# A change to a kernel

A Trainium2 kernel in Tile for eight cores. Each change is traced through the code before it is run; then its result is given, and at the end why.

## The reference

~~~python
import jax, jax.numpy as jnp
from jax import lax
import numpy as np
D_MODEL = 1024
BATCH = 1
SEQ = 2048
DEPTH = 1
DEC_BATCH = 1
DEC_SEQ = 1024
PAST_LEN = 128
MIX_WIDTH = D_MODEL
FOURIER_WIDTH = MIX_WIDTH // 2
FOURIER_GROUP_DIM = 128
FOURIER_GROUPS = FOURIER_WIDTH // FOURIER_GROUP_DIM
SGU_WIDTH = MIX_WIDTH - FOURIER_WIDTH
SGU_HEAD_DIM = 128
SGU_HEADS = SGU_WIDTH // SGU_HEAD_DIM
CHUNK = 128
IN_COLS = FOURIER_WIDTH + 2 * SGU_WIDTH
D_FF = 2816
CONV_WIDTH = 3
EPS = 1e-6
kernel_name = "fnet_gmlp_hybrid_encoder"
def _rmsnorm(x, g):
    xf = x.astype(jnp.float32)
    y = xf * lax.rsqrt(jnp.mean(xf * xf, axis=-1, keepdims=True) + EPS)
    return (y * g.astype(jnp.float32)).astype(x.dtype)
def _token_mixer(h, w_in, sgu_norm, w_spatial, b_spatial, w_out):
    b, s, _ = h.shape
    z = h @ w_in
    zf = z[..., :FOURIER_WIDTH].reshape(b, s, FOURIER_GROUPS, FOURIER_GROUP_DIM)
    f = jnp.fft.fft2(zf.astype(jnp.float32), axes=(1, 3), norm="ortho").real
    f = f.astype(h.dtype).reshape(b, s, FOURIER_WIDTH)
    zs = jax.nn.gelu(z[..., FOURIER_WIDTH:])
    u = zs[..., :SGU_WIDTH]
    v = zs[..., SGU_WIDTH:].reshape(b, s, SGU_HEADS, SGU_HEAD_DIM)
    v = _rmsnorm(v, sgu_norm)
    v = v.reshape(b, s // CHUNK, CHUNK, SGU_HEADS, SGU_HEAD_DIM)
    sv = jnp.einsum('hpq,bnqhc->bnphc', w_spatial, v) + b_spatial.T[None, None, :, :, None]
    g = u * sv.reshape(b, s, SGU_WIDTH)
    return jnp.concatenate([f, g], axis=-1) @ w_out
def _channel_mixer(h, w_up, conv_w, conv_b, w_down):
    a = h @ w_up
    ap = jnp.pad(a, ((0, 0), (1, 1), (0, 0)))
    a = ap[:, :-2] * conv_w[0] + ap[:, 1:-1] * conv_w[1] + ap[:, 2:] * conv_w[2] + conv_b
    gate, up = a[..., :D_FF], a[..., D_FF:]
    return (jax.nn.gelu(gate) * up) @ w_down
def _trunk(x, pre_mix_norm, w_in, sgu_norm, w_spatial, b_spatial, w_out, post_mix_norm,
           pre_ffn_norm, w_up, conv_w, conv_b, w_down, post_ffn_norm):
    for l in range(DEPTH):
        m = _token_mixer(_rmsnorm(x, pre_mix_norm[l]), w_in[l], sgu_norm[l],
                         w_spatial[l], b_spatial[l], w_out[l])
        x = x + _rmsnorm(m, post_mix_norm[l])
        c = _channel_mixer(_rmsnorm(x, pre_ffn_norm[l]), w_up[l], conv_w[l], conv_b[l], w_down[l])
        x = x + _rmsnorm(c, post_ffn_norm[l])
    return x
def setup_float32(seed: int = 0) -> dict:
    key = jax.random.key(0)
    ks = jax.random.split(key, 16)
    f32 = jnp.float32
    nrm = lambda k, shp, sc: jax.random.normal(k, shp, f32) * sc
    gain = lambda k, shp: 1.0 + 0.05 * jax.random.normal(k, shp, f32)
    return {
        "x_prompt": jax.random.normal(ks[0], (BATCH, SEQ, D_MODEL), f32),
        "x_sample": jax.random.normal(ks[1], (DEC_BATCH, DEC_SEQ, D_MODEL), f32),
        "pre_mix_norm": gain(ks[2], (DEPTH, D_MODEL)),
        "w_in": nrm(ks[3], (DEPTH, D_MODEL, IN_COLS), D_MODEL ** -0.5),
        "sgu_norm": gain(ks[4], (DEPTH, SGU_HEADS, SGU_HEAD_DIM)),
        "w_spatial": nrm(ks[5], (DEPTH, SGU_HEADS, CHUNK, CHUNK), CHUNK ** -0.5),
        "b_spatial": nrm(ks[6], (DEPTH, SGU_HEADS, CHUNK), 0.02),
        "w_out": nrm(ks[7], (DEPTH, MIX_WIDTH, D_MODEL), MIX_WIDTH ** -0.5),
        "post_mix_norm": gain(ks[8], (DEPTH, D_MODEL)),
        "pre_ffn_norm": gain(ks[9], (DEPTH, D_MODEL)),
        "w_up": nrm(ks[10], (DEPTH, D_MODEL, 2 * D_FF), D_MODEL ** -0.5),
        "conv_w": nrm(ks[11], (DEPTH, CONV_WIDTH, 2 * D_FF), CONV_WIDTH ** -0.5),
        "conv_b": nrm(ks[12], (DEPTH, 2 * D_FF), 0.02),
        "w_down": nrm(ks[13], (DEPTH, D_FF, D_MODEL), D_FF ** -0.5),
        "post_ffn_norm": gain(ks[14], (DEPTH, D_MODEL)),
    }
def reference_float32(x_prompt, x_sample, pre_mix_norm, w_in, sgu_norm, w_spatial, b_spatial, w_out,
              post_mix_norm, pre_ffn_norm, w_up, conv_w, conv_b, w_down, post_ffn_norm):
    y_prompt = _trunk(x_prompt, pre_mix_norm, w_in, sgu_norm, w_spatial, b_spatial, w_out,
                      post_mix_norm, pre_ffn_norm, w_up, conv_w, conv_b, w_down, post_ffn_norm)
    y_sample = _trunk(x_sample, pre_mix_norm, w_in, sgu_norm, w_spatial, b_spatial, w_out,
                      post_mix_norm, pre_ffn_norm, w_up, conv_w, conv_b, w_down, post_ffn_norm)
    return (y_prompt, y_sample)
_drawn_inputs = setup_float32
def setup_float32(seed=0):
    import zlib
    import numpy as np
    out = dict(_drawn_inputs(seed))
    spreads = {}
    factors = {'b_spatial': 4.877, 'conv_b': 3.523}
    for name, (base, spread) in spreads.items():
        noise = np.random.default_rng([zlib.crc32(name.encode()), seed]).standard_normal(out[name].shape)
        drawn = base * np.exp(spread * noise) if base else spread * noise
        out[name] = __import__('jax').numpy.asarray(drawn.astype(out[name].dtype))
    for name, factor in factors.items():
        out[name] = (out[name] * factor).astype(out[name].dtype)
    return out
def setup_inputs():
    return {k: jnp.asarray(v).astype(jnp.bfloat16) for k, v in setup_float32(0).items()}
def reference(**inputs):
    out = reference_float32(**{k: v.astype(jnp.float32) for k, v in inputs.items()})
    return jax.tree.map(lambda v: v.astype(jnp.bfloat16), out)
~~~

## The kernel

This version passes the check below. Lines that stand in the diff are not repeated here, as marked.

~~~python
import ml_dtypes
import numpy as np
import concourse.bass as bass
import concourse.tile as tile
from concourse import mybir
BF = mybir.dt.bfloat16
F32 = mybir.dt.float32
ALU = mybir.AluOpType
ACTF = mybir.ActivationFunctionType
AX = mybir.AxisListType
GROUPS = [list(range(8))]
D = 1024
FF = 2816
NT = FF // 128
EPS = 1e-6
def input_shard_spec():
    return {}
def _tables():
    c = np.arange(128)
    d = np.arange(64)
    ta = np.cos(2 * np.pi * np.outer(c, d) / 128) / np.sqrt(128)
    t64 = np.cos(np.pi * c)[:, None] / np.sqrt(128)
    tb = np.sin(2 * np.pi * np.outer(c, np.arange(1, 64)) / 128) / np.sqrt(128)
    tch = np.concatenate([ta, t64, tb], axis=1)
    out = np.zeros((8, 128, 2, 8, 257), np.float64)
    p = np.arange(128)
    for i in range(8):
        kp = 128 * i + np.arange(129)
        ks = 128 * i + np.arange(128)
        for r in range(8):
            tp = 128 * r + 1 + p
            ang = 2 * np.pi * ((tp[:, None] * kp[None, :]) % 2048) / 2048
            w = np.where(tp == 1024, 0.5, 1.0)[:, None] / np.sqrt(2048)
            out[i, :, 0, r, :129] = np.cos(ang) * w
            out[i, :, 1, r, :129] = -np.sin(ang) * w
            ts = 128 * r + p
            ang = 2 * np.pi * ((ts[:, None] * ks[None, :]) % 1024) / 1024
            out[i, :, 0, r, 129:] = np.cos(ang) / np.sqrt(1024)
# ... lines 39 to 93 stand in the diff
            in_=tab_d[bass.ds(pid, 1), :, :].rearrange("o p f -> (o p) f"),
# ... lines 95 to 108 stand in the diff
            nc.sync.dma_start(out=wo_f[p0 : p0 + 64, ct, :], in_=wo[b : b + 64, :])
            nc.sync.dma_start(out=wo_r[p0 + 1 : p0 + 64, ct, :], in_=drev[g, 1:64, :])
        nc.sync.dma_start(
            out=wo_f[0:4, 2, :], in_=wo[0:512, :].rearrange("(g d) n -> g d n", g=4)[:, 64, :]
        )
        for g, d0, n, ct, p0 in ((0, 1, 63, 2, 4), (1, 1, 61, 2, 67), (1, 62, 2, 3, 0), (2, 1, 63, 3, 2), (3, 1, 63, 3, 65)):
# ... lines 115 to 127 stand in the diff
            r = work.tile([128, 4], F32, name="rstd", tag="rstd", bufs=8)
            nc.gpsimd.tensor_tensor(r[:rows_, :n], e[:rows_, :n], nhalf[:rows_, :n], ALU.pow)
            return r
        def meansq(src, rows_=128):
            junk = work.tile([128, D], BF, name="junk", tag="junk", bufs=2)
            ms = work.tile([128, 1], F32, name="ms", tag="ms", bufs=8)
# ... lines 134 to 186 stand in the diff
            inc = cc.remote_dma_broadcast_einops(
# ... lines 188 to 194 stand in the diff
        nc.tensor.transpose(ptv[:, 4, :4], srow[:], idn[:4, :4])
# ... lines 196 to 227 stand in the diff
            for ul in range(2):
                h = 2 * up + ul
                for k in range(8):
                    nc.tensor.matmul(
                        pu[:, ul, 0:384], lhsT=w_in[:, k, 512 + h * 128 : 640 + h * 128], rhs=hT[:, k, 0:384],
                        start=(k == 0), stop=(k == 7),
                    )
                nc.scalar.activation(uT[:, h, :], pu[:, ul, 0:384], ACTF.Gelu_apprx_tanh)
        gT = epool.tile([128, 4, 384], BF, name="gT")
        for h in range(4):
            ps = small()
            for c in range(3):
# ... lines 240 to 246 stand in the diff
            )
            nc.vector.tensor_tensor(gT[:, h, :], t[:].rearrange("p c q -> p (c q)"), uT[:, h, :], ALU.mult)
        for ct in range(4):
# ... lines 250 to 331 stand in the diff
        hmid = hall[:, 1:9, :]
        with tc.collective(replica_groups=GROUPS, shared_outs=[hmid], sems=1) as cc:
            inc = cc.remote_dma_broadcast_einops(
# ... lines 335 to 411 stand in the diff
~~~

## The check

Each version is built for the chip and then run in the instruction-level simulator with its race detector on. The run must end, and the outputs must be finite and agree with the reference within bounds. A version can fail by a data race, a semaphore race, a deadlock, NaN or inf, wrong values, a read of memory that it has not written, or a refusal by the build. The simulator fills memory that was never written with NaN and refuses most reads of bytes that still belong to an earlier tile. Tile gives a tile its slot at its first write; tiles of one tag take their slots in the order in which the code first writes them, while other ready work may be reordered; a deadlock over slots is found when the kernel is built. The race detector takes semaphore waits and drains, with what follows from them, as order. Queue order serves between TensorE's matmuls and transposes, except in the row-tile case below; on another engine it does not order a compute instruction's write after an earlier compute instruction's read, whatever the distance. It also counts as data races, when nothing orders them, two engines on one PSUM bank and 32-partition quadrant, reads included; two matmuls from different row tiles of one tiling mode into one bank and quadrant; and two Pool instructions in which different Q7 cores both read or both write the same 16 partitions, the cores being counted from each operand's start partition. A wait on an engine's compute instruction covers its earlier compute instructions. Most reads of SBUF or PSUM bytes last written under another tensor's name are refused, padding included.

## Change 1, to the kernel above

~~~diff
--- before.py
+++ after.py
@@ -39,55 +39,65 @@
             out[i, :, 1, r, 129:] = -np.sin(ang) / np.sqrt(1024)
     bf = ml_dtypes.bfloat16
     return tch.astype(bf), out.reshape(8, 128, 2 * 8 * 257).astype(bf)
-CB, CS, CA = 0, 1, 2
+CS, CB, CA = 0, 1, 2
+ORDER = (CA, CB, CS)
 def kernel(tc, ins, outs):
+    with tc.manual_schedule():
+        _kernel(tc, ins, outs)
+def _kernel(tc, ins, outs):
     nc = tc.nc
     xp, xs = ins["x_prompt"], ins["x_sample"]
     tch_np, tab_np = _tables()
     tch_d = nc.inline_tensor(tch_np, name="dft_channel_table")
     tab_d = nc.inline_tensor(tab_np, name="dft_token_table")
     idn_d = nc.inline_tensor(np.eye(128).astype(ml_dtypes.bfloat16), name="identity_table")
-    pid = nc.partition_id()
     from contextlib import ExitStack
     with ExitStack() as top:
         const = top.enter_context(tc.sbuf_pool(name="const", bufs=1))
         work = top.enter_context(tc.sbuf_pool(name="work", bufs=2))
         psum = top.enter_context(tc.psum_pool(name="psum", bufs=1))
-        def big():
-            return psum.tile([128, 2, 512], F32, name="pbig", tag="big", bufs=3)
-        def small():
-            return psum.tile([128, 512], F32, name="psm", tag="sm", bufs=2)
+        wpool = top.enter_context(tc.sbuf_pool(name="wup", bufs=4))
         early = ExitStack()
         epool = early.enter_context(tc.sbuf_pool(name="early", bufs=1))
+        def big():
+            return psum.tile([128, 2, 512], F32, name="pbig", tag="big", bufs=2)
+        def small():
+            return psum.tile([128, 512], F32, name="psm", tag="sm", bufs=4)
+        def tpt():
+            return psum.tile([128, 8, 128], BF, name="tp", tag="sm", bufs=4)
+        nc.scalar.preload_act_table(ACTF.Gelu_apprx_tanh)
+        idn = const.tile([128, 128], BF, name="idn")
+        nc.scalar.dma_start(out=idn[:], in_=idn_d[:, :])
+        def bcast(eng, name, ap, n):
+            t = const.tile([128, n], BF, name=name)
+            eng.dma_start(out=t[:], in_=ap.partition_broadcast(128))
+            return t
+        g1 = bcast(nc.scalar, "g1", ins["pre_mix_norm"][0], D)
+        tch = const.tile([128, 128], BF, name="tch")
+        nc.scalar.dma_start(out=tch[:], in_=tch_d[:, :])
+        pid = nc.sync.partition_id()
+        pid_v = nc.vector.partition_id()
         x_t = [const.tile([128, D], BF, name=f"x{c}") for c in range(3)]
+        x_e = epool.tile([2, D], BF, name="x_e")
+        w_in = epool.tile([128, 8, 1536], BF, name="w_in")
+        w_in_v = ins["w_in"][0].rearrange("(k p) c -> p k c", p=128)
         nc.sync.dma_start(out=x_t[CA][:], in_=xp[0, bass.ds(pid * 128, 128), :])
         nc.sync.dma_start(out=x_t[CB][:], in_=xp[0, bass.ds((15 - pid) * 128, 128), :])
-        nc.sync.dma_start(out=x_t[CS][:], in_=xs[0, bass.ds(pid * 128, 128), :])
-        x_e = epool.tile([2, D], BF, name="x_e")
+        nc.sync.dma_start(out=w_in[:, :, 0:256], in_=w_in_v[:, :, 0:256])
         nc.sync.dma_start(out=x_e[0:1, :], in_=xp[0, bass.ds((pid + 1) * 128, 1), :])
         nc.sync.dma_start(out=x_e[1:2, :], in_=xp[0, 0:1, :])
-        def bcast(name, ap, n):
-            t = const.tile([128, n], BF, name=name)
-            nc.scalar.dma_start(out=t[:], in_=ap.partition_broadcast(128))
-            return t
-        g1 = bcast("g1", ins["pre_mix_norm"][0], D)
-        idn = const.tile([128, 128], BF, name="idn")
-        nc.scalar.dma_start(out=idn[:], in_=idn_d[:, :])
-        w_in = epool.tile([128, 8, 1536], BF, name="w_in")
-        w_in_v = ins["w_in"][0].rearrange("(k p) c -> p k c", p=128)
-        nc.sync.dma_start(out=w_in[:, :, 0:512], in_=w_in_v[:, :, 0:512])
-        tch = const.tile([128, 128], BF, name="tch")
-        nc.scalar.dma_start(out=tch[:], in_=tch_d[:, :])
+        nc.sync.dma_start(out=x_t[CS][:], in_=xs[0, bass.ds(pid * 128, 128), :])
+        nc.sync.dma_start(out=w_in[:, :, 256:512], in_=w_in_v[:, :, 256:512])
         nc.sync.dma_start(out=w_in[:, :, 1024:1536], in_=w_in_v[:, :, 1024:1536])
         nc.sync.dma_start(out=w_in[:, :, 512:1024], in_=w_in_v[:, :, 512:1024])
         wsp = epool.tile([128, 4, 128], BF, name="wsp")
-        nc.scalar.dma_start(out=wsp[:], in_=ins["w_spatial"][0].rearrange("h p q -> p h q"))
+        nc.sync.dma_start(out=wsp[:], in_=ins["w_spatial"][0].rearrange("h p q -> p h q"))
         rows = epool.tile([44, 4, 128], BF, name="rows")
-        nc.scalar.dma_start(out=rows[:, 0:3, :], in_=ins["conv_w"][0].rearrange("j (t p) -> t j p", p=128))
-        nc.scalar.dma_start(out=rows[:, 3, :], in_=ins["conv_b"][0].rearrange("(t p) -> t p", p=128))
+        nc.sync.dma_start(out=rows[:, 0:3, :], in_=ins["conv_w"][0].rearrange("j (t p) -> t j p", p=128))
+        nc.sync.dma_start(out=rows[:, 3, :], in_=ins["conv_b"][0].rearrange("(t p) -> t p", p=128))
         srow = epool.tile([4, 128], BF, name="srow")
-        nc.scalar.dma_start(out=srow[:], in_=ins["sgu_norm"][0])
-        bsp = bcast("bsp", ins["b_spatial"][0].rearrange("h p -> (h p)"), 512)
+        nc.sync.dma_start(out=srow[:], in_=ins["sgu_norm"][0])
+        bsp = bcast(nc.sync, "bsp", ins["b_spatial"][0].rearrange("h p -> (h p)"), 512)
         tab = epool.tile([128, 2, 8, 257], BF, name="tab")
         nc.sync.dma_start(
             out=tab[:].rearrange("p a r k -> p (a r k)"),
@@ -95,14 +105,13 @@
         )
         wo_g = epool.tile([128, 4, D], BF, name="wo_g")
         wo = ins["w_out"][0]
-        nc.sync.dma_start(out=wo_g[:], in_=wo[512:1024, :].rearrange("(h p) n -> p h n", p=128))
-        wo_f = epool.tile([128, 4, D], BF, name="wo_f")
-        wo_r = epool.tile([128, 4, D], BF, name="wo_r")
         drev = nc.dram_tensor("wo_rev", [4, 64, D], BF)
         nc.sync.dma_start(
             out=drev[:, 1:64, :], in_=wo[0:512, :].rearrange("(g d) n -> g d n", g=4)[:, 127:64:-1, :]
         )
-        nc.gpsimd.memset(wo_r[:], 0.0)
+        nc.sync.dma_start(out=wo_g[:], in_=wo[512:1024, :].rearrange("(h p) n -> p h n", p=128))
+        wo_f = epool.tile([128, 4, D], BF, name="wo_f")
+        wo_r = epool.tile([128, 4, D], BF, name="wo_r")
         for g in range(4):
             ct, p0 = g // 2, 64 * (g % 2)
             b = 128 * g
@@ -115,13 +124,28 @@
             b = 128 * g
             nc.sync.dma_start(out=wo_f[p0 : p0 + n, ct, :], in_=wo[b + d0 : b + d0 + n, :])
             nc.sync.dma_start(out=wo_r[p0 : p0 + n, ct, :], in_=drev[g, d0 : d0 + n, :])
-        g2 = bcast("g2", ins["post_mix_norm"][0], D)
-        g3 = bcast("g3", ins["pre_ffn_norm"][0], D)
-        g4 = bcast("g4", ins["post_ffn_norm"][0], D)
+        g2 = bcast(nc.sync, "g2", ins["post_mix_norm"][0], D)
+        g3 = bcast(nc.sync, "g3", ins["pre_ffn_norm"][0], D)
+        wup_v = ins["w_up"][0].rearrange("(k p) c -> p k c", p=128)
+        wup = {}
+        def load_up(i):
+            wg = wpool.tile([128, 8, 256], BF, name="wg", tag="wg")
+            wu = wpool.tile([128, 8, 256], BF, name="wu", tag="wu")
+            nc.sync.dma_start(out=wg[:], in_=wup_v[:, :, i * 256 : i * 256 + 256])
+            nc.sync.dma_start(out=wu[:], in_=wup_v[:, :, FF + i * 256 : FF + i * 256 + 256])
+            wup[i] = (wg, wu)
+        for i in range(4):
+            load_up(i)
+        g4 = bcast(nc.sync, "g4", ins["post_ffn_norm"][0], D)
         nhalf = const.tile([128, 4], F32, name="nhalf")
         nc.gpsimd.memset(nhalf[:], -0.5)
         ones = const.tile([1, 129], BF, name="ones")
         nc.gpsimd.memset(ones[:], 1.0 / np.sqrt(2048.0))
+        nc.gpsimd.memset(wo_r[:, 0:2, :], 0.0)
+        nc.gpsimd.memset(wo_r[0:4, 2, :], 0.0)
+        hall = const.tile([128, 10, 48], BF, name="hall")
+        nc.vector.memset(hall[:, 0, :], 0.0)
+        nc.vector.memset(hall[:, 9, :], 0.0)
         def rstd_of(ms, rows_=128, n=1):
             e = work.tile([128, 4], F32, name="mse", tag="mse", bufs=4)
             nc.vector.tensor_scalar(e[:rows_, :n], ms, EPS, None, op0=ALU.add)
@@ -134,53 +158,79 @@
             nc.scalar.activation(junk[:rows_, :], src, ACTF.Square, scale=1.0 / 32.0, accum_out=ms[:rows_, :])
             return ms
         hT = epool.tile([128, 8, 386], BF, name="hT")
-        for c, src, n, col in (
-            (CA, x_t[CA], 128, 256),
-            (CB, x_t[CB], 128, 0),
-            (None, x_e, 2, 384),
-            (CS, x_t[CS], 128, 128),
-        ):
-            ms = meansq(src[:n, :], n)
+        def norm1(src, n, on_dve=False):
+            xg = work.tile([128, D], BF, name="xg", tag="xg", bufs=2)
+            if on_dve:
+                junk = work.tile([128, D], BF, name="junk", tag="junk", bufs=2)
+                ms = work.tile([128, 1], F32, name="ms", tag="ms", bufs=8)
+                nc.vector.scalar_tensor_tensor(
+                    junk[:n, :], src[:n, :], 1.0 / 1024.0, src[:n, :], ALU.mult, ALU.mult, accum_out=ms[:n, :]
+                )
+            else:
+                ms = meansq(src[:n, :], n)
+            nc.vector.tensor_tensor(xg[:n, :], src[:n, :], g1[:n, :], ALU.mult)
+            return xg, ms
+        def norm2(xg, ms, n, col, dst):
             r = rstd_of(ms[:n, :], n)
             h = work.tile([128, D], BF, name="h", tag="h", bufs=2)
-            nc.vector.scalar_tensor_tensor(h[:n, :], src[:n, :], r[:n, 0:1], g1[:n, :], ALU.mult, ALU.mult)
-            tp = psum.tile([128, 8, 128], BF, name="tp", tag="sm", bufs=2)
+            nc.vector.tensor_scalar(h[:n, :], xg[:n, :], r[:n, 0:1], None, op0=ALU.mult)
+            tp = tpt()
             for k in range(8):
                 nc.tensor.transpose(tp[:, k, :n], h[:n, k * 128 : (k + 1) * 128], idn[:n, :n])
-            nc.scalar.copy(hT[:, :, col : col + n], tp[:, :, :n])
+            nc.scalar.copy(dst[:, 0:4, col : col + n], tp[:, 0:4, :n])
+            nc.vector.tensor_copy(dst[:, 4:8, col : col + n], tp[:, 4:8, :n])
+        nA = norm1(x_t[CA], 128)
+        nB = norm1(x_t[CB], 128)
+        norm2(*nA, 128, 256, hT)
+        nE = norm1(x_e, 2, on_dve=True)
+        norm2(*nB, 128, 128, hT)
+        norm2(*nE, 2, 384, hT)
+        nS = norm1(x_t[CS], 128)
         zE = epool.tile([128, 4, 128], BF, name="zE")
         zO = epool.tile([128, 4, 128], BF, name="zO")
-        zS = epool.tile([128, 4, 129], BF, name="zS")
+        zS = epool.tile([128, 4, 128], BF, name="zS")
+        z0 = epool.tile([128, 4, 1], BF, name="z0")
         for gp in range(2):
             pz = big()
             for gl in range(2):
                 g = 2 * gp + gl
                 for k in range(8):
                     nc.tensor.matmul(
-                        pz[:, gl, 0:386], lhsT=w_in[:, k, g * 128 : (g + 1) * 128], rhs=hT[:, k, :],
+                        pz[:, gl, 0:258], lhsT=w_in[:, k, g * 128 : (g + 1) * 128], rhs=hT[:, k, 128:386],
                         start=(k == 0), stop=(k == 7),
                     )
                 rev = work.tile([128, 128], F32, name="rev", tag="rev", bufs=2)
                 nc.scalar.copy(rev[:], pz[:, gl, 127::-1])
-                nc.vector.tensor_tensor(zE[:, g, :], pz[:, gl, 257:385], rev[:], ALU.add)
-                nc.vector.tensor_tensor(zO[:, g, :], pz[:, gl, 257:385], rev[:], ALU.subtract)
-                nc.scalar.copy(zS[:, g, 0:128], pz[:, gl, 128:256])
-                nc.scalar.copy(zS[:, g, 128:129], pz[:, gl, 385:386])
+                nc.scalar.copy(z0[:, g, :], pz[:, gl, 257:258])
+                nc.vector.tensor_tensor(zE[:, g, :], pz[:, gl, 129:257], rev[:], ALU.add)
+                nc.vector.tensor_tensor(zO[:, g, :], pz[:, gl, 129:257], rev[:], ALU.subtract)
+            if gp == 0:
+                norm2(*nS, 128, 0, hT)
+        pzs = small()
+        for g in range(4):
+            for k in range(8):
+                nc.tensor.matmul(
+                    pzs[:, g * 128 : g * 128 + 128], lhsT=w_in[:, k, g * 128 : (g + 1) * 128], rhs=hT[:, k, 0:128],
+                    start=(k == 0), stop=(k == 7),
+                )
+        nc.scalar.copy(zS[:].rearrange("p g t -> p (g t)"), pzs[:])
         ymine = epool.tile([128, 2, 512], BF, name="ymine")
         y0 = epool.tile([1, 260], BF, name="y0")
-        py = big()
-        py0 = small()
+        def chan(py, se, so):
+            for g in range(4):
+                nc.tensor.matmul(py[:, 64 * g : 64 * g + 64], lhsT=se[:, g, :], rhs=tch[:, 0:64], start=True, stop=True)
+                nc.tensor.matmul(py[:, 256 + g : 257 + g], lhsT=se[:, g, :], rhs=tch[:, 64:65], start=True, stop=True)
+                nc.tensor.matmul(
+                    py[:, 260 + 63 * g : 323 + 63 * g], lhsT=so[:, g, :], rhs=tch[:, 65:128], start=True, stop=True
+                )
+        pyp, pys, py0 = small(), small(), small()
+        chan(pyp, zE, zO)
+        nc.vector.tensor_copy(ymine[:, 0, :], pyp[:])
         for g in range(4):
-            for half, se, so in ((0, zE[:, g, :], zO[:, g, :]), (1, zS[:, g, 0:128], zS[:, g, 0:128])):
-                nc.tensor.matmul(py[:, half, 64 * g : 64 * g + 64], lhsT=se, rhs=tch[:, 0:64], start=True, stop=True)
-                nc.tensor.matmul(py[:, half, 256 + g : 257 + g], lhsT=se, rhs=tch[:, 64:65], start=True, stop=True)
-                nc.tensor.matmul(
-                    py[:, half, 260 + 63 * g : 323 + 63 * g], lhsT=so, rhs=tch[:, 65:128], start=True, stop=True
-                )
-            nc.tensor.matmul(py0[0:1, 64 * g : 64 * g + 64], lhsT=zS[:, g, 128:129], rhs=tch[:, 0:64], start=True, stop=True)
-            nc.tensor.matmul(py0[0:1, 256 + g : 257 + g], lhsT=zS[:, g, 128:129], rhs=tch[:, 64:65], start=True, stop=True)
-        nc.scalar.copy(ymine[:, 0, :], py[:, 0, :])
-        nc.vector.tensor_copy(ymine[:, 1, :], py[:, 1, :])
+            nc.tensor.matmul(py0[0:1, 64 * g : 64 * g + 64], lhsT=z0[:, g, :], rhs=tch[:, 0:64], start=True, stop=True)
+            nc.tensor.matmul(py0[0:1, 256 + g : 257 + g], lhsT=z0[:, g, :], rhs=tch[:, 64:65], start=True, stop=True)
+        chan(pys, zS, zS)
+        nc.scalar.copy(ymine[:, 1, :], pys[:])
         nc.vector.tensor_copy(y0[:], py0[0:1, 0:260])
         yall = epool.tile([128, 8, 1024], BF, name="yall")
         with tc.collective(replica_groups=GROUPS, shared_outs=[yall[:]], sems=1) as cc:
@@ -188,7 +238,36 @@
                 yall[:], ymine[:].rearrange("p a f -> p (a f)"), remote_sem=cc.sems[0], repeat="R p f -> S p R f"
             )
             cc.wait_inc(cc.sems[0], inc, acquire=[yall[:]])
-        ptv = psum.tile([128, 8, 128], BF, name="ptv", tag="sm", bufs=2)
+        vn = []
+        def v_norm1(c, pv):
+            v = work.tile([128, 512], BF, name="v", tag="v", bufs=3)
+            nc.scalar.activation(v[:], pv[:], ACTF.Gelu_apprx_tanh)
+            sq = work.tile([128, 4, 128], BF, name="sq", tag="sq", bufs=2)
+            v4 = v[:].rearrange("p (h c) -> p h c", h=4)
+            nc.vector.tensor_tensor(sq[:], v4, v4, ALU.mult)
+            ms4 = work.tile([128, 4], F32, name="ms4", tag="ms4", bufs=2)
+            nc.vector.tensor_reduce(ms4[:], sq[:], AX.X, ALU.add)
+            m4 = work.tile([128, 4], F32, name="m4", tag="m4", bufs=3)
+            nc.vector.tensor_scalar(m4[:], ms4[:], 1.0 / 128.0, EPS, op0=ALU.mult, op1=ALU.add)
+            r = work.tile([128, 4], F32, name="rstd4", tag="rstd4", bufs=3)
+            nc.gpsimd.tensor_tensor(r[:], m4[:], nhalf[:], ALU.pow)
+            return v4, r
+        def v_norm2(c, v4, r):
+            vnc = epool.tile([128, 4, 128], BF, name=f"vn{c}")
+            nc.vector.tensor_tensor(vnc[:], v4, r[:].unsqueeze(2).to_broadcast([128, 4, 128]), ALU.mult)
+            vn.append(vnc)
+        vs = []
+        for c in range(3):
+            pv = small()
+            for k in range(8):
+                nc.tensor.matmul(
+                    pv[:], lhsT=hT[:, k, c * 128 : (c + 1) * 128], rhs=w_in[:, k, 1024:1536],
+                    start=(k == 0), stop=(k == 7),
+                )
+            vs.append(v_norm1(c, pv))
+            if c:
+                v_norm2(c - 1, *vs[c - 1])
+        ptv = tpt()
         cw = const.tile([128, 4, 44], F32, name="cw")
         for j in range(4):
             nc.tensor.transpose(ptv[:, j, :44], rows[:, j, :], idn[:44, :44])
@@ -196,32 +275,12 @@
         nc.vector.tensor_copy(cw[:], ptv[:, 0:4, :44])
         sg = const.tile([128, 4], F32, name="sg")
         nc.vector.tensor_copy(sg[:], ptv[:, 4, :4])
-        ptw = psum.tile([128, 8, 128], BF, name="ptw", tag="sm", bufs=2)
+        ptw = tpt()
         wspT = epool.tile([128, 4, 128], BF, name="wspT")
         for h in range(4):
             nc.tensor.transpose(ptw[:, h, :], wsp[:, h, :], idn[:])
         nc.vector.tensor_copy(wspT[:], ptw[:, 0:4, :])
-        vn = []
-        for c in range(3):
-            pv = small()
-            for k in range(8):
-                nc.tensor.matmul(
-                    pv[:], lhsT=hT[:, k, c * 128 : (c + 1) * 128], rhs=w_in[:, k, 1024:1536],
-                    start=(k == 0), stop=(k == 7),
-                )
-            v = work.tile([128, 512], BF, name="v", tag="v", bufs=2)
-            nc.scalar.activation(v[:], pv[:], ACTF.Gelu_apprx_tanh)
-            sq = work.tile([128, 4, 128], BF, name="sq", tag="sq", bufs=2)
-            v4 = v[:].rearrange("p (h c) -> p h c", h=4)
-            nc.vector.tensor_tensor(sq[:], v4, v4, ALU.mult)
-            ms4 = work.tile([128, 4], F32, name="ms4", tag="ms4", bufs=2)
-            nc.vector.tensor_reduce(ms4[:], sq[:], AX.X, ALU.add)
-            m4 = work.tile([128, 4], F32, name="m4", tag="m4", bufs=2)
-            nc.vector.tensor_scalar(m4[:], ms4[:], 1.0 / 128.0, None, op0=ALU.mult)
-            r = rstd_of(m4[:], 128, 4)
-            vnc = epool.tile([128, 4, 128], BF, name=f"vn{c}")
-            nc.vector.tensor_tensor(vnc[:], v4, r[:].unsqueeze(2).to_broadcast([128, 4, 128]), ALU.mult)
-            vn.append(vnc)
+        v_norm2(2, *vs[2])
         uT = epool.tile([128, 4, 384], BF, name="uT")
         for up in range(2):
             pu = big()
@@ -240,7 +299,7 @@
                 nc.tensor.matmul(
                     ps[:, c * 128 : (c + 1) * 128], lhsT=vn[c][:, h, :], rhs=wspT[:, h, :], start=True, stop=True
                 )
-            t = work.tile([128, 3, 128], F32, name="svt", tag="svt", bufs=2)
+            t = work.tile([128, 3, 128], BF, name="svt", tag="svt", bufs=2)
             nc.vector.scalar_tensor_tensor(
                 t[:], ps[:, 0:384].rearrange("p (c q) -> p c q", c=3), sg[:, h : h + 1],
                 bsp[:, h * 128 : (h + 1) * 128].unsqueeze(1).to_broadcast([128, 3, 128]), ALU.mult, ALU.add,
@@ -250,82 +309,154 @@
             nc.gpsimd.tensor_tensor(
                 wo_f[:, ct, :], wo_f[:, ct, :], wo_r[:, ct, :], ALU.add if ct < 2 else ALU.subtract
             )
-        pm = []
-        for c in range(3):
-            m = big()
+        fT = epool.tile([128, 4, 384], BF, name="fT")
+        def token_transform():
+            for ct in (0, 1, 3, 2):
+                pf = small()
+                cols = slice(ct * 128, ct * 128 + 128)
+                cs = 0 if ct < 2 else 1
+                for r in range(8):
+                    nc.tensor.matmul(
+                        pf[:, 0:129], lhsT=yall[:, r, cols], rhs=tab[:, cs, r, 0:129],
+                        start=(r == 0), stop=(r == 7 and ct >= 2),
+                    )
+                if ct < 2:
+                    nc.tensor.matmul(pf[:, 0:129], lhsT=y0[:, cols], rhs=ones[:], start=False, stop=True)
+                for r in range(8):
+                    nc.tensor.matmul(
+                        pf[:, 129:257], lhsT=yall[:, r, 512 + ct * 128 : 640 + ct * 128], rhs=tab[:, cs, r, 129:257],
+                        start=(r == 0), stop=(r == 7),
+                    )
+                nc.scalar.copy(fT[:, ct, CA * 128 : CA * 128 + 128], pf[:, 0:128])
+                nc.vector.tensor_scalar(
+                    fT[:, ct, CB * 128 : CB * 128 + 128], pf[:, 128:0:-1], 1.0 if ct < 2 else -1.0, None, op0=ALU.mult
+                )
+                nc.scalar.copy(fT[:, ct, CS * 128 : CS * 128 + 128], pf[:, 129:257])
+            p64 = small()
+            for r in range(8):
+                nc.tensor.matmul(
+                    p64[0:4, 0:129], lhsT=yall[:, r, 256:260], rhs=tab[:, 0, r, 0:129], start=(r == 0), stop=False
+                )
+            nc.tensor.matmul(p64[0:4, 0:129], lhsT=y0[:, 256:260], rhs=ones[:], start=False, stop=True)
+            for r in range(8):
+                nc.tensor.matmul(
+                    p64[0:4, 129:257], lhsT=yall[:, r, 768:772], rhs=tab[:, 0, r, 129:257],
+                    start=(r == 0), stop=(r == 7),
+                )
+            nc.scalar.copy(fT[0:4, 2, CA * 128 : CA * 128 + 128], p64[0:4, 0:128])
+            nc.vector.tensor_copy(fT[0:4, 2, CB * 128 : CB * 128 + 128], p64[0:4, 128:0:-1])
+            nc.scalar.copy(fT[0:4, 2, CS * 128 : CS * 128 + 128], p64[0:4, 129:257])
+        h2T = const.tile([128, 8, 3, 130], BF, name="h2T")
+        x2 = {}
+        pm = {}
+        def out_g(c):
+            pm[c] = big()
             for half in range(2):
                 for h in range(4):
                     nc.tensor.matmul(
-                        m[:, half, :], lhsT=gT[:, h, c * 128 : (c + 1) * 128],
+                        pm[c][:, half, :], lhsT=gT[:, h, c * 128 : (c + 1) * 128],
                         rhs=wo_g[:, h, half * 512 : half * 512 + 512], start=(h == 0), stop=False,
                     )
-            pm.append(m)
-        fT = epool.tile([128, 4, 384], BF, name="fT")
-        p64 = None
-        for ct in (0, 1, 3, 2):
-            pf = small()
-            cols = slice(ct * 128, ct * 128 + 128)
-            cs = 0 if ct < 2 else 1
-            for r in range(8):
-                nc.tensor.matmul(
-                    pf[:, 0:129], lhsT=yall[:, r, cols], rhs=tab[:, cs, r, 0:129],
-                    start=(r == 0), stop=(r == 7 and ct >= 2),
-                )
-            if ct < 2:
-                nc.tensor.matmul(pf[:, 0:129], lhsT=y0[:, cols], rhs=ones[:], start=False, stop=True)
-            for r in range(8):
-                nc.tensor.matmul(
-                    pf[:, 129:257], lhsT=yall[:, r, 512 + ct * 128 : 640 + ct * 128], rhs=tab[:, cs, r, 129:257],
-                    start=(r == 0), stop=(r == 7),
-                )
-            if ct == 2:
-                p64 = small()
-                for r in range(8):
-                    nc.tensor.matmul(
-                        p64[0:4, 0:129], lhsT=yall[:, r, 256:260], rhs=tab[:, 0, r, 0:129], start=(r == 0), stop=False
-                    )
-                nc.tensor.matmul(p64[0:4, 0:129], lhsT=y0[:, 256:260], rhs=ones[:], start=False, stop=True)
-                for r in range(8):
-                    nc.tensor.matmul(
-                        p64[0:4, 129:257], lhsT=yall[:, r, 768:772], rhs=tab[:, 0, r, 129:257],
-                        start=(r == 0), stop=(r == 7),
-                    )
-            nc.scalar.copy(fT[:, ct, 128:256], pf[:, 129:257])
-            nc.scalar.copy(fT[:, ct, 256:384], pf[:, 0:128])
-            nc.vector.tensor_scalar(fT[:, ct, 0:128], pf[:, 128:0:-1], 1.0 if ct < 2 else -1.0, None, op0=ALU.mult)
-            if ct == 2:
-                nc.scalar.copy(fT[0:4, ct, 128:256], p64[0:4, 129:257])
-                nc.scalar.copy(fT[0:4, ct, 256:384], p64[0:4, 0:128])
-                nc.vector.tensor_copy(fT[0:4, ct, 0:128], p64[0:4, 128:0:-1])
-        h2T = const.tile([128, 8, 3, 130], BF, name="h2T")
-        x2 = []
-        for c in range(3):
-            m = pm[c]
+        def out_f(c):
             for half in range(2):
                 for ct in range(4):
                     nc.tensor.matmul(
-                        m[:, half, :], lhsT=fT[:, ct, c * 128 : (c + 1) * 128],
+                        pm[c][:, half, :], lhsT=fT[:, ct, c * 128 : (c + 1) * 128],
                         rhs=wo_f[:, ct, half * 512 : half * 512 + 512], start=False, stop=(ct == 3),
                     )
-            mf = m[:].rearrange("p a f -> p (a f)")
-            r = rstd_of(meansq(mf)[:])
-            t = work.tile([128, D], F32, name="mt", tag="mt", bufs=2)
-            nc.vector.scalar_tensor_tensor(t[:], mf, r[:, 0:1], g2[:], ALU.mult, ALU.mult)
-            xx = const.tile([128, D], F32, name=f"x2_{c}")
-            nc.vector.tensor_tensor(xx[:], t[:], x_t[c][:], ALU.add)
-            x2.append(xx)
-            r2 = rstd_of(meansq(xx[:])[:])
+        def chain(c):
+            mf = pm[c][:].rearrange("p a f -> p (a f)")
+            ms = meansq(mf)
+            t = work.tile([128, D], BF, name="mt", tag="mt", bufs=2)
+            nc.vector.tensor_tensor(t[:], mf, g2[:], ALU.mult)
+            r = rstd_of(ms[:])
+            xx = const.tile([128, D], BF, name=f"x2_{c}")
+            nc.vector.scalar_tensor_tensor(xx[:], t[:], r[:, 0:1], x_t[c][:], ALU.mult, ALU.add)
+            x2[c] = xx
+            ms = meansq(xx[:])
+            xg = work.tile([128, D], BF, name="xg", tag="xg", bufs=2)
+            nc.vector.tensor_tensor(xg[:], xx[:], g3[:], ALU.mult)
+            r2 = rstd_of(ms[:])
             h = work.tile([128, D], BF, name="h", tag="h", bufs=2)
-            nc.vector.scalar_tensor_tensor(h[:], xx[:], r2[:, 0:1], g3[:], ALU.mult, ALU.mult)
-            tp = psum.tile([128, 8, 128], BF, name="tp", tag="sm", bufs=2)
+            nc.vector.tensor_scalar(h[:], xg[:], r2[:, 0:1], None, op0=ALU.mult)
+            return h
+        def tpose(c, h):
+            tp = tpt()
             for k in range(8):
                 nc.tensor.transpose(tp[:, k, :], h[:, k * 128 : (k + 1) * 128], idn[:])
-            nc.scalar.copy(h2T[:, :, c, 1:129], tp[:])
+            nc.scalar.copy(h2T[:, 0:4, c, 1:129], tp[:, 0:4, :])
+            nc.vector.tensor_copy(h2T[:, 4:8, c, 1:129], tp[:, 4:8, :])
+        actT = None
+        pairs = {}
+        def new_pair(t, use_big):
+            if use_big:
+                b = big()
+                pairs[t] = (b[:, 0, 0:390], b[:, 1, 0:390])
+            else:
+                pairs[t] = (small()[:, 0:390], small()[:, 0:390])
+        def up_mm(t, s, out, rhs):
+            wt = wup[t // 2][s]
+            tl = t % 2
+            for k in range(8):
+                nc.tensor.matmul(
+                    out, lhsT=wt[:, k, tl * 128 : tl * 128 + 128], rhs=rhs(k), start=(k == 0), stop=(k == 7)
+                )
+        def up_chunk(t, c):
+            for s in range(2):
+                up_mm(t, s, pairs[t][s][:, c * 130 + 1 : c * 130 + 129], lambda k: h2T[:, k, c, 1:129])
+        def up_halo(t):
+            for s in range(2):
+                o = pairs[t][s].rearrange("p (c f) -> p c f", c=3)[:, :, 0:130:129]
+                up_mm(t, s, o, lambda k: h2T[:, k, :, 0:130:129])
+        def up_all(t):
+            for s in range(2):
+                up_mm(t, s, pairs[t][s], lambda k: h2T[:, k, :, :].rearrange("p c f -> p (c f)"))
+        def conv(t):
+            res = []
+            for s in range(2):
+                a3 = pairs[t][s].rearrange("p (c f) -> p c f", c=3)
+                j = s * NT + t
+                t1 = work.tile([128, 3, 128], F32, name="t1", tag="t1", bufs=3)
+                nc.scalar.activation(
+                    t1[:], a3[:, :, 1:129], ACTF.Identity, bias=cw[:, 3, j : j + 1], scale=cw[:, 1, j : j + 1]
+                )
+                t2 = work.tile([128, 3, 128], F32, name="t2", tag="t2", bufs=3)
+                nc.vector.scalar_tensor_tensor(t2[:], a3[:, :, 0:128], cw[:, 0, j : j + 1], t1[:], ALU.mult, ALU.add)
+                t3 = work.tile([128, 384], BF, name="t3", tag="t3", bufs=4)
+                nc.vector.scalar_tensor_tensor(
+                    t3[:].rearrange("p (c f) -> p c f", c=3), a3[:, :, 2:130], cw[:, 2, j : j + 1], t2[:],
+                    ALU.mult, ALU.add,
+                )
+                res.append(t3)
+            gl = work.tile([128, 384], BF, name="gl", tag="gl", bufs=3)
+            nc.scalar.activation(gl[:], res[0][:], ACTF.Gelu_apprx_tanh)
+            nc.gpsimd.tensor_tensor(actT[:, t, :], gl[:], res[1][:], ALU.mult)
+        c1, c2, c3 = ORDER
+        out_g(c1)
+        token_transform()
+        out_f(c1)
+        ch1 = chain(c1)
+        out_g(c2)
+        out_f(c2)
+        ch2 = chain(c2)
+        out_g(c3)
+        out_f(c3)
+        tpose(c1, ch1)
+        ch3 = chain(c3)
+        new_pair(0, False)
+        up_chunk(0, c1)
+        new_pair(1, True)
+        up_chunk(1, c1)
+        new_pair(2, True)
+        up_chunk(2, c1)
+        tpose(c2, ch2)
+        for t in range(3):
+            up_chunk(t, c2)
+        tpose(c3, ch3)
+        for t in range(3):
+            up_chunk(t, c3)
         halo = const.tile([128, 8, 3, 2], BF, name="halo")
         nc.vector.tensor_copy(halo[:], h2T[:, :, :, 1:129:127])
-        hall = const.tile([128, 10, 48], BF, name="hall")
-        nc.vector.memset(hall[:, 0, :], 0.0)
-        nc.vector.memset(hall[:, 9, :], 0.0)
         h9 = hall[:, 9, :].rearrange("p (k c e) -> p k c e", k=8, c=3)
         nc.vector.tensor_copy(h9[:, :, CA, 0:1], halo[:, :, CB, 0:1])
         nc.vector.tensor_copy(h9[:, :, CB, 1:2], halo[:, :, CA, 1:2])
@@ -335,77 +466,71 @@
                 hmid, halo[:].rearrange("p k c e -> p (k c e)"), remote_sem=cc.sems[0], repeat="R p f -> S p R f"
             )
             cc.wait_inc(cc.sems[0], inc, acquire=[hmid])
-        left = hall[:, bass.ds(pid, 1), :].rearrange("p o (k c e) -> p (o k) c e", k=8, c=3)
-        right = hall[:, bass.ds(pid + 2, 1), :].rearrange("p o (k c e) -> p (o k) c e", k=8, c=3)
-        nc.vector.tensor_copy(h2T[:, :, CS : CA + 1, 0], left[:, :, CS : CA + 1, 1])
+        left = hall[:, bass.ds(pid_v, 1), :].rearrange("p o (k c e) -> p (o k) c e", k=8, c=3)
+        right = hall[:, bass.ds(pid_v + 2, 1), :].rearrange("p o (k c e) -> p (o k) c e", k=8, c=3)
+        for c in (CS, CA):
+            nc.vector.tensor_copy(h2T[:, :, c, 0:1], left[:, :, c, 1:2])
+            nc.vector.tensor_copy(h2T[:, :, c, 129:130], right[:, :, c, 0:1])
         nc.vector.tensor_copy(h2T[:, :, CB, 129:130], left[:, :, CB, 0:1])
-        nc.vector.tensor_copy(h2T[:, :, CS : CA + 1, 129], right[:, :, CS : CA + 1, 0])
         nc.vector.tensor_copy(h2T[:, :, CB, 0:1], right[:, :, CB, 1:2])
         early.close()
-        late = top.enter_context(tc.sbuf_pool(name="late", bufs=1, reuse_waits="tile"))
-        wdn = late.tile([128, NT, D], BF, name="wdn")
+        late = ExitStack()
+        lpool = late.enter_context(tc.sbuf_pool(name="late", bufs=1, reuse_waits="tile"))
+        wdn = lpool.tile([128, NT, D], BF, name="wdn")
         wdn_v = ins["w_down"][0].rearrange("(t p) n -> p t n", p=128)
-        wup_v = ins["w_up"][0].rearrange("(k p) c -> p k c", p=128)
-        actT = late.tile([128, NT, 384], BF, name="actT")
-        for tp_ in range(NT // 2):
-            wg = late.tile([128, 8, 256], BF, name="wg", tag="wg", bufs=4)
-            wu = late.tile([128, 8, 256], BF, name="wu", tag="wu", bufs=4)
-            nc.sync.dma_start(out=wg[:], in_=wup_v[:, :, tp_ * 256 : tp_ * 256 + 256])
-            nc.sync.dma_start(out=wu[:], in_=wup_v[:, :, FF + tp_ * 256 : FF + tp_ * 256 + 256])
-            nc.sync.dma_start(out=wdn[:, 2 * tp_ : 2 * tp_ + 2, :], in_=wdn_v[:, 2 * tp_ : 2 * tp_ + 2, :])
-            for tl in range(2):
-                t = 2 * tp_ + tl
-                pa = big()
-                res = []
-                for s, wt in ((0, wg), (1, wu)):
-                    for k in range(8):
-                        nc.tensor.matmul(
-                            pa[:, s, 0:390], lhsT=wt[:, k, tl * 128 : tl * 128 + 128],
-                            rhs=h2T[:, k, :, :].rearrange("p c f -> p (c f)"), start=(k == 0), stop=(k == 7),
-                        )
-                    a3 = pa[:, s, 0:390].rearrange("p (c f) -> p c f", c=3)
-                    j = s * NT + t
-                    t1 = work.tile([128, 3, 128], F32, name="t1", tag="t1", bufs=3)
-                    nc.scalar.activation(
-                        t1[:], a3[:, :, 1:129], ACTF.Identity, bias=cw[:, 3, j : j + 1], scale=cw[:, 1, j : j + 1]
-                    )
-                    t2 = work.tile([128, 3, 128], F32, name="t2", tag="t2", bufs=3)
-                    nc.vector.scalar_tensor_tensor(
-                        t2[:], a3[:, :, 0:128], cw[:, 0, j : j + 1], t1[:], ALU.mult, ALU.add
-                    )
-                    t3 = work.tile([128, 384], BF, name="t3", tag="t3", bufs=4)
-                    nc.vector.scalar_tensor_tensor(
-                        t3[:].rearrange("p (c f) -> p c f", c=3), a3[:, :, 2:130], cw[:, 2, j : j + 1], t2[:],
-                        ALU.mult, ALU.add,
-                    )
-                    res.append(t3)
-                gl = work.tile([128, 384], BF, name="gl", tag="gl", bufs=3)
-                nc.scalar.activation(gl[:], res[0][:], ACTF.Gelu_apprx_tanh)
-                nc.gpsimd.tensor_tensor(actT[:, t, :], gl[:], res[1][:], ALU.mult)
-        outv = {}
-        for c in (CB, CA, CS):
+        actT = lpool.tile([128, NT, 384], BF, name="actT")
+        new_pair(3, False)
+        for c in ORDER:
+            up_chunk(3, c)
+        for t in range(4):
+            up_halo(t)
+            conv(t)
+        for t in range(4, NT):
+            if t % 2 == 0:
+                i = t // 2 + 2
+                if i < NT // 2:
+                    load_up(i)
+                i = t // 2 - 2
+                if i < 9:
+                    nc.sync.dma_start(out=wdn[:, 2 * i : 2 * i + 2, :], in_=wdn_v[:, 2 * i : 2 * i + 2, :])
+                if i == 8:
+                    nc.sync.dma_start(out=wdn[:, 18:22, :], in_=wdn_v[:, 18:22, :])
+            new_pair(t, t % 2 == 0)
+            up_all(t)
+            conv(t)
+        for n, c in enumerate(ORDER):
             pd = big()
+            cg = work.tile([128, D], BF, name="mt", tag="mt", bufs=2)
+            ms2 = work.tile([128, 2], F32, name="ms2", tag="ms2", bufs=2)
             for half in range(2):
+                hs = slice(half * 512, half * 512 + 512)
                 for t in range(NT):
                     nc.tensor.matmul(
-                        pd[:, half, :], lhsT=actT[:, t, c * 128 : (c + 1) * 128],
-                        rhs=wdn[:, t, half * 512 : half * 512 + 512], start=(t == 0), stop=(t == NT - 1),
-                    )
-            pf = pd[:].rearrange("p a f -> p (a f)")
-            r = rstd_of(meansq(pf)[:])
-            t = work.tile([128, D], F32, name="mt", tag="mt", bufs=2)
-            nc.vector.scalar_tensor_tensor(t[:], pf, r[:, 0:1], g4[:], ALU.mult, ALU.mult)
+                        pd[:, half, :], lhsT=actT[:, t, c * 128 : (c + 1) * 128], rhs=wdn[:, t, hs],
+                        start=(t == 0), stop=(t == NT - 1),
+                    )
+                junk = work.tile([128, D], BF, name="junk", tag="junk", bufs=2)
+                nc.scalar.activation(
+                    junk[:, 0:512], pd[:, half, :], ACTF.Square, scale=1.0 / 32.0, accum_out=ms2[:, half : half + 1]
+                )
+                nc.vector.tensor_tensor(cg[:, hs], pd[:, half, :], g4[:, hs], ALU.mult)
+            e = work.tile([128, 4], F32, name="mse", tag="mse", bufs=4)
+            nc.vector.scalar_tensor_tensor(e[:, 0:1], ms2[:, 0:1], EPS, ms2[:, 1:2], ALU.add, ALU.add)
+            r = work.tile([128, 4], F32, name="rstd", tag="rstd", bufs=8)
+            nc.gpsimd.tensor_tensor(r[:, 0:1], e[:, 0:1], nhalf[:, 0:1], ALU.pow)
             yt = work.tile([128, D], BF, name="yt", tag="yt", bufs=3)
-            nc.vector.tensor_tensor(yt[:], t[:], x2[c][:], ALU.add)
-            yo = late.tile([128, 8, D], BF, name="yo", tag="yo", bufs=2)
+            for half in range(2):
+                hs = slice(half * 512, half * 512 + 512)
+                nc.vector.scalar_tensor_tensor(yt[:, hs], cg[:, hs], r[:, 0:1], x2[c][:, hs], ALU.mult, ALU.add)
+            yo = lpool.tile([128, 8, D], BF, name="yo", tag="yo", bufs=2)
             with tc.collective(replica_groups=GROUPS, shared_outs=[yo[:]], sems=1) as cc:
                 inc = cc.remote_dma_broadcast_einops(yo[:], yt[:], remote_sem=cc.sems[0], repeat="R p f -> S p R f")
                 cc.wait_inc(cc.sems[0], inc, acquire=[yo[:]])
-            for r in range(8):
-                if c == CS:
-                    o = outs[1][0, 128 * r : 128 * r + 128, :]
-                elif c == CA:
-                    o = outs[0][0, 128 * r : 128 * r + 128, :]
-                else:
-                    o = outs[0][0, 128 * (15 - r) : 128 * (15 - r) + 128, :]
-                nc.sync.dma_start(out=o, in_=yo[:, r, :])
+            if c == CS:
+                nc.sync.dma_start(out=outs[1][0].rearrange("(r p) f -> p r f", p=128), in_=yo[:])
+            elif c == CA:
+                nc.sync.dma_start(out=outs[0][0, 0:1024, :].rearrange("(r p) f -> p r f", p=128), in_=yo[:])
+            else:
+                for r in range(8):
+                    nc.sync.dma_start(out=outs[0][0, 128 * (15 - r) : 128 * (15 - r) + 128, :], in_=yo[:, r, :])
+        late.close()
~~~

### Trace

1. Hunks in order.
 - Header and loads: chunk indices become CS, CB, CA = 0, 1, 2. The body runs under `tc.manual_schedule()`, and `pid` is split into a sync and a vector register. PSUM tags become big bufs=2 and sm bufs=4. `wpool` is opened before `early`, and DMAs change queue and order.
 - Output weights: `nc.gpsimd.memset(wo_r[:], 0.0)` is removed before the `wo_r` DMAs. Two partial memsets of `wo_r` appear after `ones`. `hall` is allocated and its rows 0 and 9 are cleared early. `load_up` preloads four pairs.
 - Norm: split into `norm1` and `norm2`, new tag `xg`. `hT` columns become CS 0, CB 128, CA 256, extra 384.
 - Channel transform: `z0`, `pzs`, `chan`. V path: `v_norm1` and `v_norm2`, moved up. `svt` becomes BF.
 - Token transform, output projection, `chain`, `tpose`, `new_pair`, `up_chunk`, `up_halo`, `conv`.
 - Halo reads, `late` pool, `wdn` loads, halved final norm, merged output DMAs.

2. PSUM space. big is 2 × 2 banks and sm is 4 × 1 bank, 8 banks in all. It fits exactly.

3. SBUF space, in bytes per partition, each tile rounded to 32.
 - const: 256 + 2048 + 256 + 6144 + 1024 + 6144 + 32 + 288 + 960 + 704 + 32 + 6240 + 96 + 6144 = 30368.
 - work: mse 128, rstd 256, junk 4096, ms 256, xg 4096, h 4096, rev 1024, v 3072, sq 2048, small statistics 256, svt 1536, mt 4096, t1 and t2 9216, t3 3072, gl 2304, ms2 64, yt 6144, together 45760.
 - wup: 8 × 4096 = 32768.
 - early: x_e 2048, w_in 24576, wsp 1024, rows 1024, srow 256, tab 8224, wo tiles 24576, hT 6176, z tiles 3104, ymine 2048, y0 544, yall 16384, vn 3072, wspT 1024, uT, gT and fT 9216, together 103296.
 - Sum 212192. The Trainium skill's SBUF page gives about 208 KiB usable, which is 212992. That fits, with only a few hundred bytes spare. The late pool (45056 + 16896 + 32768 = 94720) is smaller than early.

4. Norm columns. `rhs=hT[:, k, 128:386]` is 258 wide: CB at 0:128, CA at 128:256, row `(pid+1)*128` at 256, token 0 at 257. `pz[:, gl, 129:257]` is tokens 128·pid+1 up to 128·pid+128, and `pz[:, gl, 127::-1]` pairs token 2048−tp. Both agree with the table's `tp`. `z0` takes column 257, token 0. CS columns 0:128 are first read by `pzs`, after `norm2(*nS, 128, 0, hT)`.

5. Slots of `xg` (2). nA and nB fill both. `norm2(*nA, ...)` reads the first before nE's `xg` write, and `norm2(*nB, ...)` and nE's read precede nS. No cycle.

6. Do ACT and DVE collide on one bank in `norm2`, where `nc.scalar.copy(dst[:, 0:4, ...` and `nc.vector.tensor_copy(dst[:, 4:8, ...` read one `tp`? Reads do collide by bank and quadrant, but Tile's bank tracking orders two engines within one PSUM tensor. The same covers `chain` and `conv`.

7. `wo_r`, whose initialisation moved. Writers in text order: first, in `for g in range(4)`, `nc.sync.dma_start(out=wo_r[p0 + 1 : p0 + 64, ct, :], in_=drev[g, 1:64, :])`.
 - g=0 gives ct 0 rows 1:64, g=1 ct 0 rows 65:128, g=2 ct 1 rows 1:64, g=3 ct 1 rows 65:128.
 - The second loop fills ct 2 rows 4:67 and 67:128, then ct 3 rows 0:2, 2:65 and 65:128.
 - Only afterwards, past `ones`, stands `nc.gpsimd.memset(wo_r[:, 0:2, :], 0.0)`.

 Does that memset cover loaded rows? It names all 128 partitions of ct 0 and 1, so all four 63-row loads lie inside it. The overlap is a write after a write, and Tile keeps such pairs in traced order: the memset waits for the DMAs, then clears what they brought. In the old text the memset preceded the loads and left only rows 0 and 64 at zero. Here every row of ct 0 and 1 is zero.

8. Following it on: `nc.gpsimd.tensor_tensor(wo_f[:, ct, :], wo_f[:, ct, :], wo_r[:, ct, :], ALU.add if ct < 2 else ALU.subtract)` now adds zero for ct 0 and 1. The cosine features need `wo[d] + wo[128-d]`, since frequencies d and 128−d share one even part. Only `wo[d]` remains, so 63 of the 128 output rows of each of four groups lose their even part. `out_f` sums this into `pm`; the following norm rescales but cannot restore it. Every token is affected, by a sizeable fraction of the mixer's result. The values stay finite.

9. Does the other partial memset repeat the fault? `wo_r[0:4, 2, :]` covers rows 0:4, while DMAs to ct 2 start at row 4. It is disjoint, and with it ct 2 is wholly written.

10. Could the late memset hang Pool? It waits on SP DMAs that come before `load_up`; none of them waits on Pool. Slow, not a cycle.

11. big slots: `pm[c1]`, `pm[c2]`, then `pm[c3]` after `chain(c1)`. Pair 1 follows `chain(c2)` and pair 2 follows `chain(c3)`. All needed readers stand earlier.

12. sm slots: pair 0 holds two until `conv(0)`, and `tpose(c2)` and `tpose(c3)` use the others. Pair 3 needs two before `conv(0)`. With slots drawn from a free pool, the two transpose slots serve once their copies finish.

13. Accumulation bits. `up_chunk` and `up_halo` each finish a group before the next `start` in that bank; clearing bits keeps data. Chunk columns 1:129, 131:259, 261:389 and halo columns 0, 129, 130, 259, 260, 389 tile 0:390. `out_g` leaves its group open with no other start in those banks until `out_f`.

14. Streaming weights. At t=4, `load_up(4)` reuses pair 0's slot after `conv(1)`'s matmuls. At t=16 it loads 10, the last. `wdn`: t=4 loads 0:2, t=20 loads 16:18 and 18:22. Complete.

15. Halo: `hall` rows 0 and 9 are cleared before the `h9` copies, and rows 1:9 arrive by the collective. `pid_v` serves vector reads, `pid` the sync DMAs.

16. Final norm: `(ms2[0] + EPS) + ms2[1]` is the mean square plus EPS. `x2` and `mt` in BF cost rounding only.

17. Weighing. The clearing of `wo_r` ct 0 and 1 after their loads is certain on every schedule that respects traced order. The thin SBUF margin and the sm slots of pair 3 are possible but unsupported failures. The forecast is a finished run with finite, wrong outputs.

Verdict before the run: it gives wrong values (chance of passing: 4 in 100).

### Result

The version gave wrong values.

~~~text
AssertionError: relative error 3.069736e-01 > 2e-2
assert 0.3069736146676368 < 0.02
~~~

## Trying a fix

Step 7 found this fault, and step 8 its effect: the message's relative error 3.069736e-01, against the bound 2e-2, comes from `nc.gpsimd.memset(wo_r[:, 0:2, :], 0.0)` running after the loads. The repair clears before them; `wo_r[0:4, 2, :]` touches no loaded row and stays.

~~~diff
--- before.py
+++ after.py
@@ -113,4 +113,5 @@
         wo_f = epool.tile([128, 4, D], BF, name="wo_f")
         wo_r = epool.tile([128, 4, D], BF, name="wo_r")
+        nc.gpsimd.memset(wo_r[:, 0:2, :], 0.0)
         for g in range(4):
             ct, p0 = g // 2, 64 * (g % 2)
@@ -142,5 +143,4 @@
         ones = const.tile([1, 129], BF, name="ones")
         nc.gpsimd.memset(ones[:], 1.0 / np.sqrt(2048.0))
-        nc.gpsimd.memset(wo_r[:, 0:2, :], 0.0)
         nc.gpsimd.memset(wo_r[0:4, 2, :], 0.0)
         hall = const.tile([128, 10, 48], BF, name="hall")
~~~

With the clear traced first, the four 63-row loads land over zeros, and only rows 0 and 64 of ct 0 and 1 stay zero, as before the change. The memset waits on nothing, so the sync DMAs behind it cannot deadlock. No tile or slot is added, so the space totals hold. The halo indices, accumulation groups and weight ranges recount correctly; a second fault hidden behind the first remains the main risk. Chance of passing: 88 in 100.

The patched version passed the check.

The pass confirms that clearing ct 0 and 1 before the loads cures the fault; the patched version was not run on a chip. The patch gives up the late place of that memset: the four loads into ct 0 and 1 of `wo_r` now wait for it, as they waited for the whole clear before the change. `wo_r[0:4, 2, :]` keeps its new place, and no other printed place needs mending.

## Why change 1 failed

The deciding rule is Tile's: writes to the same bytes are a dependency in the order traced, so the later text wins and nothing races. Before the change `nc.gpsimd.memset(wo_r[:], 0.0)` stood ahead of every load into `wo_r` and protected them. A chip would be harmed too: the program itself clears the weights in that order.

The trace in hindsight. The forecast was right, and by the real cause. Step 7 decided it by listing the row ranges of the four loads and putting the memset after them; step 8 carried the loss to the output, and step 9 rightly cleared the ct 2 memset, which the patched version leaves where the change put it.

One detail is false and does not bear on the verdict: step 14 speaks of `conv(1)`'s matmuls, but `conv` issues none, and the last matmuls to read `wup[0]` are those of `up_halo(1)`.

The patched version keeps the pools and tags, which settles for the build and simulator the doubts about the thin SBUF margin and the sm slots of pair 3 in step 12, where the free pool stood only as a condition. The wait of step 10 on the ct 0 and 1 loads is gone from the patched version; that it was no hang is settled by the failing run, which ended in a comparison of values. The passing run shows no second fault.

To carry over. When a change moves a memset that pads a tile also filled by DMA, compare its range with every load's rows and its place in the text with theirs: under Tile the later overlapping write wins, without any race to report.
